# A change to a kernel

A Trainium2 kernel in Tile. Each change is traced through the code before it is run; then its result is given, and at the end why.

## The inputs

From the reference program:

~~~python
D_MODEL = 1024
BATCH = 1
SEQ = 256
DEPTH = 2
D_SSM = D_MODEL // 2
SSM_GROUP = 16
SSM_GROUPS = D_SSM // SSM_GROUP
SSM_STATE = 64
DT_MIN = 1e-3
DT_MAX = 1e-1
D_ATTN = D_MODEL - D_SSM
HEAD_DIM = 64
N_HEADS = D_ATTN // HEAD_DIM
MOBA_BLOCK = 256
MOBA_TOPK = 3
Q_CHUNK = 32
REL_BUCKETS = 32
REL_MAX_DIST = 128
CONV_WIDTH = 31
D_CONV = D_MODEL
FFN_HIDDEN = 2816
FFN_CONV_WIDTH = 3
N_EVEN = (DEPTH + 1) // 2
N_ODD = DEPTH // 2
EPS = 1e-6
_first_inputs = first_inputs
_narrow_inputs = first_inputs
GRID_W = 64
CTX_LEN = 256
N_MIXERS = 2
N_MLA = (DEPTH + 1) // 2
N_HYENA = DEPTH // 2
MLA_HEADS = 16
QK_NOPE = 64
QK_ROPE = 32
QK_DIM = QK_NOPE + QK_ROPE
V_HEAD = 64
Q_LORA = 512
KV_LORA = 256
ROPE_THETA = 10000.0
Q_BLOCK = 128
HY_BANDS = 16
HY_POS_DIM = 1 + 2 * HY_BANDS
HY_FILTER_HIDDEN = 64
HY_DECAY_SLOW = math.log(100.0) / 1.5
HY_DECAY_FAST = math.log(100.0) / 0.3
HY_FILTER_INIT = 0.02
D_FF = 2816
F32 = jnp.float32
_drawn_inputs = setup_inputs
def setup_inputs(seed=0):
    out = dict(first_inputs(seed))
    for name, value in second_inputs(seed + 1).items():
        if name != "x":
            out[name + "_2"] = value
    return out
def setup_inputs(seed=0):
    import zlib
    import numpy as np
    out = dict(_drawn_inputs(seed))
    spreads = {}
    factors = {'ctx_2': 8.0,
     'c_ctx_2': 8.0,
     'mod_b_2': 8.0,
     'norm_mix_g_2': 8.0,
     'norm_ffn_g_2': 22.964,
     'mla_w_dq_2': 8.0,
     'mla_g_q_2': 8.0,
     'mla_w_uq_2': 8.0,
     'mla_w_dkv_2': 6.514,
     'mla_g_kv_2': 8.0,
     'mla_w_uk_2': 8.0,
     'mla_w_uv_2': 6.418,
     'mla_w_o_2': 6.906,
     'hy_b_in_2': 8.0,
     'hy_conv_b_2': 8.0,
     'hy_f_b1_2': 4.041,
     'hy_f_freq1_2': 8.0,
     'hy_f_b2_2': 3.249,
     'hy_f_freq2_2': 8.0,
     'hy_decay_2': 4.539,
     'hy_b_out_2': 64.0,
     'ffn_conv_b_2': 61.019}
    for name, (base, spread) in spreads.items():
        noise = np.random.default_rng([zlib.crc32(name.encode()), seed]).standard_normal(out[name].shape)
        drawn = base * np.exp(spread * noise) if base else spread * noise
        out[name] = jnp.asarray(drawn.astype(out[name].dtype))
    for name, factor in factors.items():
        out[name] = (out[name] * factor).astype(out[name].dtype)
    return out
~~~

## The kernel

This version passes the check below. Parts that the changes do not touch are left out, as marked.

~~~python
import itertools
import math
from contextlib import ExitStack, contextmanager, nullcontext
from functools import partial
import numpy as np
import concourse.bass as bass
import concourse.tile as tile
from concourse import mybir
F32 = mybir.dt.float32
F32R = mybir.dt.float32r
I32 = mybir.dt.int32
AF = mybir.ActivationFunctionType
# ... lines 13 to 15 left out
P = 128
# ... lines 17 to 22 left out
TWO_PI = 2.0 * math.pi
# ... lines 24 to 38 left out
def constants():
# ... lines 40 to 46 left out
    ang = 2 * np.pi * (((2 * f[:, None] + 1) * t[None, :]) % 1024) / 1024
    c["hy_fre"], c["hy_fim"] = kt(np.cos(ang)), kt(np.sin(ang))
    ang = 2 * np.pi * (((2 * f[:, None] + 1) * (2 * t[None, :128] + 1)) % 2048) / 2048
# ... lines 50 to 54 left out
    ang = 2 * np.pi * (((2 * f[:, None] + 1) * (2 * t[None, :] + 1)) % 1024) / 1024
    cosm, sinm = np.cos(ang), np.sin(ang)
    f, n = np.arange(32), np.arange(32)
    ang = 2 * np.pi * (((2 * f[:, None] + 1) * (2 * n[None, :] + 1)) % 256) / 256
# ... lines 59 to 65 left out
    for n in (256, 64):
        ang = 2 * np.pi * (((2 * np.arange(n // 2)[:, None] + 1) * tau[None, :]) % (2 * n)) / (2 * n)
# ... lines 68 to 72 left out
    wpos = (2.0 * math.pi * np.arange(T, dtype=f32) / T).astype(f32)
# ... lines 74 to 86 left out
    cs, sn = np.cos(an).astype(np.float64).T, np.sin(an).astype(np.float64).T
# ... lines 88 to 121 left out
def pack(inp):
# ... lines 123 to 140 left out
    for nm in ("ssm_a_re", "ssm_a_im"):
        add(nm, i[nm][0].reshape(16, 2, 64).transpose(1, 2, 0).reshape(P, 16))
    ld = np.broadcast_to(i["ssm_log_dt"][0].reshape(16, 2, 1), (16, 2, 64))
    add("ssm_log_dt", ld.transpose(1, 2, 0).reshape(P, 16))
    for nm in ("ssm_b_re", "ssm_b_im"):
        add(nm, i[nm][0].reshape(16, 2, 64, 16).transpose(1, 2, 0, 3).reshape(P, 256))
    for nm in ("ssm_c_re", "ssm_c_im"):
        add(nm, i[nm][0].reshape(16, 2, 16, 64).transpose(1, 3, 0, 2).reshape(P, 256))
# ... lines 149 to 160 left out
    for nm in ("cm_b_in", "cm_dw_b", "cm_ln_g", "cm_ln_b", "cm_b_out"):
        add(nm, col(i[nm][0]))
# ... lines 163 to 181 left out
    for j, nm in enumerate(("hy_f_b1_2", "hy_f_freq1_2", "hy_f_b2_2", "hy_f_freq2_2")):
        h64[:64, j] = h64[64:, j] = i[nm][0]
# ... lines 184 to 236 left out
class Front:
    late, blocks = 5, 12
    def __init__(self, net, x, layer, gain, sh):
        self.net, self.x, self.layer, self.gain, self.sh = net, x, layer, gain, sh
        self.n, self.rest, self.held, self.r = 0, [], [], None
    def chunk(self, k):
# ... lines 243 to 246 left out
        if k == self.late:
# ... lines 248 to 251 left out
            s2 = self.sh[:, :, None].to_broadcast([P, DC, 2])
            net.split(self.zh[:, :, T:], self.zl[:, :, T:], s2)
        for k in ks:
            x, zh, zl = self.x[:, k, :], self.zh[:, k, :T], self.zl[:, k, :T]
            nc.scalar.activation(zh, x, AF.Copy, scale=self.g[:, k : k + 1])
            nc.vector.scalar_tensor_tensor(zl, x, self.g[:, k : k + 1], zh.bitcast(F32), op0=ALU.mult, op1=ALU.subtract)
# ... lines 258 to 269 left out
    def block(self, ps, wh, wl, evac):
# ... lines 271 to 274 left out
        if self.n == 0 or self.n == self.spread:
            with net.tc.issue_after(net.last.ins):
                r = next(self.stats)
# ... lines 278 to 285 left out
        for ps, evac in self.held:
# ... lines 287 to 292 left out
        self.held = []
        ks, self.rest = self.rest[:1], self.rest[1:]
        if ks:
            net.scaled(self.x, ks, self.r, self.g, self.sh, self.hi, self.lo)
class Net:
# ... lines 298 to 309 left out
        self.per = e(tc.tile_pool(name="per", bufs=1, reuse_waits="tile"))
        self.raw = e(tc.tile_pool(name="raw", bufs=5, reuse_waits="tile"))
        self.raws = [(self.raw, "raw")]
        self.mraw = e(tc.tile_pool(name="mraw", bufs=3, reuse_waits="tile"))
        self.hip = e(tc.tile_pool(name="hip", bufs=3, reuse_waits="tile"))
        self.lop = e(tc.tile_pool(name="lop", bufs=3, reuse_waits="tile"))
        self.tmp = e(tc.tile_pool(name="tmp", bufs=3, reuse_waits="tile"))
        self.ps = e(tc.tile_pool(name="ps", bufs=1, reuse_waits="tile", space=bass.MemoryType.PSUM))
        self.dram = e(tc.tile_pool(name="dram", bufs=1, reuse_waits="tile", space=bass.MemoryType.DRAM))
    def parall(self, name):
        t, w = next((t, w) for t, w in zip((self.p0, self.p1, self.p2), self.where) if name in w)
# ... lines 321 to 324 left out
    def banks(self, **rings):
        with self.tc.tile_pool(name="bk", bufs=1, reuse_waits="tile", space=bass.MemoryType.PSUM) as p:
            self.bk = p, rings
            yield
# ... lines 329 to 335 left out
        return self.ps.tile([P, 512], F32, name="sx", tag="sx", bufs=1)
    def t(self, shape, ring, bufs=None, dt=F32, pool=None):
        bufs = bufs or {"e": 4, "n": 5}.get(ring, 3)
# ... lines 339 to 342 left out
    def split(self, hi, lo, src):
        nc = self.nc
        nc.scalar.activation(hi, src, AF.Copy)
        return nc.vector.tensor_tensor(lo, src, hi.bitcast(F32), op=ALU.subtract)
# ... lines 347 to 349 left out
            return self.raw.tile([P, 1024], F32, name="raw")
# ... lines 351 to 353 left out
    def wsplit(self, src):
        nc = self.nc
        _, k, m = src.shape
        raw = self.room()
        nc.sync.dma_start(raw[:, : k * m].rearrange("p (k m) -> p k m", m=m), src)
        hi = self.hip.tile([P, 1024], F32R, name="hi")
# ... lines 360 to 406 left out
    def reduce_arg(self, out, x, shape, name, pool):
# ... lines 408 to 410 left out
        nc.vector.tensor_scalar(k, k, MAGIC, None, op0=ALU.subtract)
# ... lines 412 to 414 left out
        nc.vector.tensor_scalar(out, out, math.pi, -math.pi, op0=ALU.min, op1=ALU.max)
    def row(self, j):
        c = self.per.tile([P, D], F32, name="crow")
        self.nc.sync.dma_start(c, self.d["c_rows"][j : j + 1, :].to_broadcast([P, D]))
        self.nc.scalar.activation(c, c, AF.Silu)
        return c
    def dotted_with(self, layer, a, b, row, out):
        nc = self.nc
        for u in range(a, b):
            w = self.mraw.tile([P, D], F32, name="mraw")
# ... lines 425 to 429 left out
            yield
    def vectors(self, names):
        cs = self.per.tile([P, DC, 43], F32, name="cs")
        self.nc.vector.memset(cs, 0.0)
        for j, nm in enumerate(names):
            self.nc.scalar.activation(cs[:, :, 11 + 12 * j], self.parall(nm), AF.Silu)
        return cs
    def modulation(self, layer, blocks, cs, outs):
# ... lines 438 to 443 left out
        def product(g, wt, src, last=False):
            nc.tensor.matmul(acc[g * 32 : g * 32 + 32, :], wt, src, start=(g not in begun), stop=last)
            begun.add(g)
        n = 0
        for b in blocks:
            for k0 in range(0, 8, 2):
# ... lines 450 to 457 left out
                if k0 % 4 and n < 8 * len(blocks):
                    yield
# ... lines 460 to 466 left out
        for j, out in enumerate(outs):
# ... lines 468 to 472 left out
        yield
# ... lines 474 to 479 left out
    def dot(self):
        if next(self.dots[0][1], self) is self:
# ... lines 482 to 484 left out
    def step(self):
        if next(self.pending[0][1], self) is self:
# ... lines 487 to 500 left out
    def fill(self, n, after=None):
# ... lines 502 to 509 left out
    def behind(self, steps):
        with self.tc.issue_after(self.last.ins):
            return next(steps, steps) is not steps
# ... lines 513 to 517 left out
    def sums(self, st, c0, sq):
        for t in range(2):
            for i, q in enumerate(sq):
# ... lines 521 to 523 left out
    def rsqrt(self, v, n=2):
        nc = self.nc
        y, u = (self.t([P, n], nm + (str(n) if n > 2 else "")) for nm in ("ny", "nu"))
# ... lines 527 to 533 left out
    def spread(self, r, y):
        for t in range(2):
            self.nc.tensor.matmul(r[:, t * P : (t + 1) * P], y[:, t : t + 1].to_broadcast([P, P]), self.ident,
                                  start=True, stop=True)
    def stats(self, sq, dim):
# ... lines 539 to 543 left out
        yield last
        r = self.sx()
        self.spread(r, y)
        yield r[:, :T]
    def rstd(self, sq, dim, before=0, behind=0):
        steps = self.stats(sq, dim)
        self.fill(before, self.last)
        self.fill(behind, next(steps))
        return next(steps)
    def stats2(self, sq, sq2, r1):
# ... lines 554 to 563 left out
        yield None
# ... lines 565 to 568 left out
        yield r[:, :T]
    def sumsq(self, sq, src, k, n, scale=1.0, pool=None):
# ... lines 571 to 573 left out
        nc.scalar.activation(s, src, AF.Square, scale=scale)
# ... lines 575 to 580 left out
    def scaled(self, x, n, r, g, sh, hi, lo):
        nc = self.nc
        for k in range(n) if isinstance(n, int) else n:
            t = self.t([P, T], "n")
            nc.vector.scalar_tensor_tensor(t, x[:, k, :], g[:, k : k + 1], r, op0=ALU.mult, op1=ALU.mult)
            if sh is None:
                last = self.split(hi[:, k, :], lo[:, k, :], t)
            else:
                nc.scalar.activation(hi[:, k, :], t, AF.Identity, bias=sh[:, k : k + 1])
                last = nc.vector.scalar_tensor_tensor(lo[:, k, :], t, sh[:, k : k + 1], hi[:, k, :].bitcast(F32),
                                                      op0=ALU.add, op1=ALU.subtract)
        return last
    def operand(self):
        return (self.per.tile([P, DC, T], F32R, name="hh"), self.per.tile([P, DC, T], F32R, name="hl"))
    def norm(self, x, sq, g, sh, fill, r=None):
        if r is None:
            r = self.rstd(sq, D, *fill)
        hi, lo = self.operand()
        self.scaled(x, DC, r, g, sh, hi, lo)
# ... lines 600 to 618 left out
    def taps(self, z, w, j, b, src, offs):
        nc = self.nc
        nc.scalar.activation(z, src, AF.Identity, bias=b[:, j : j + 1], scale=w[0][:, j : j + 1])
        for k, o in enumerate(offs[1:], 1):
            a, s = (slice(-o, T), slice(0, T + o)) if o < 0 else (slice(0, T - o), slice(o, T))
            nc.vector.scalar_tensor_tensor(z[:, a], src[:, s], w[k][:, j : j + 1], z[:, a], op0=ALU.mult, op1=ALU.add)
    @contextmanager
    def more(self, bufs):
        with self.tc.tile_pool(name="raw2", bufs=bufs, reuse_waits="tile") as p:
            self.raws.append((p, "raw2"))
            self.hold = 5
            yield
            self.raws.pop()
    def down(self, w, hi, lo, evac, every=1.0, then=None):
# ... lines 633 to 639 left out
    def ffn1(self, l, x, hi, lo, g2, sq, sq2=None, pool=None, mid=None, front=None, at={}, then=None):
        nc, d = self.nc, self.d
        with self.tc.tile_pool(name=f"ffn{l}", bufs=1, reuse_waits="tile") as fp:
# ... lines 643 to 663 left out
    def ffn2(self, l, x, hi, lo, g2, sq, mid, front=None):
        nc, d = self.nc, self.d
        with self.tc.tile_pool(name=f"ffn{l + 2}", bufs=1, reuse_waits="tile") as fp:
# ... lines 667 to 686 left out
    def softmax_t(self, s, nk, pth, ptl, qt, pool):
# ... lines 688 to 690 left out
        p = s if pool is None else self.t([P, nk], f"sp{nk}", 2, pool=pool)
# ... lines 692 to 697 left out
        for k in range(nk // P):
            nc.tensor.transpose(tr[:, k * P : (k + 1) * P], p[:, k * P : (k + 1) * P], self.ident)
        v = tr[:, :nk].rearrange("p (k q) -> p k q", q=P)
        self.split(pth[:, : nk // P, qt * P : (qt + 1) * P], ptl[:, : nk // P, qt * P : (qt + 1) * P], v)
    def ssm_params(self, sp, spt):
        nc, d, dram = self.nc, self.d, self.dram
        G = 16
        v = nc.vector
        S = [P, G]
        def small(name):
            return spt.tile(S, F32, name=name)
        are, aim = self.parall("ssm_a_re"), self.parall("ssm_a_im")
# ... lines 710 to 712 left out
        v.tensor_tensor(lr, are, dt, op=ALU.mult)
# ... lines 714 to 716 left out
        sn, cs, ab = small("s_sn"), small("s_cs"), small("s_ab")
        nc.scalar.activation(sn, th, AF.Sin)
        v.scalar_tensor_tensor(ab, th, -1.0, th, op0=ALU.mult, op1=ALU.max)
        v.tensor_scalar(ab, ab, -1.0, math.pi / 2, op0=ALU.mult, op1=ALU.add)
        nc.scalar.activation(cs, ab, AF.Sin)
        pr = sp.tile([P, 14, G], F32, name="pr")
        pi = sp.tile([P, 14, G], F32, name="pi")
        v.memset(pr[:, 0, :], 1.0)
        v.memset(pi[:, 0, :], 0.0)
        v.tensor_tensor(pr[:, 1, :], mag, cs, op=ALU.mult)
        v.tensor_tensor(pi[:, 1, :], mag, sn, op=ALU.mult)
        def cmul(o, n, a, b):
            t1 = self.t([P, 4, G], "s_t1", 1, pool=spt)[:, :n, :]
            br_, bi_ = (q[:, b : b + 1, :].to_broadcast([P, n, G]) for q in (pr, pi))
            ar_, ai_ = pr[:, a : a + n, :], pi[:, a : a + n, :]
            v.tensor_tensor(pr[:, o : o + n, :], ar_, br_, op=ALU.mult)
            v.tensor_tensor(t1, ai_, bi_, op=ALU.mult)
            v.tensor_tensor(pr[:, o : o + n, :], pr[:, o : o + n, :], t1, op=ALU.subtract)
            v.tensor_tensor(pi[:, o : o + n, :], ar_, bi_, op=ALU.mult)
            v.tensor_tensor(t1, ai_, br_, op=ALU.mult)
            v.tensor_tensor(pi[:, o : o + n, :], pi[:, o : o + n, :], t1, op=ALU.add)
# ... lines 738 to 745 left out
        v.tensor_scalar(nr, pr[:, 1, :], 1.0, None, op0=ALU.subtract)
        v.tensor_tensor(den, are, are, op=ALU.mult)
# ... lines 748 to 750 left out
        v.tensor_tensor(cr, nr, are, op=ALU.mult)
        v.tensor_tensor(t, pi[:, 1, :], aim, op=ALU.mult)
        v.tensor_tensor(cr, cr, t, op=ALU.add)
        v.tensor_tensor(cr, cr, den, op=ALU.mult)
        v.tensor_tensor(ci, pi[:, 1, :], are, op=ALU.mult)
        v.tensor_tensor(t, nr, aim, op=ALU.mult)
        v.tensor_tensor(ci, ci, t, op=ALU.subtract)
# ... lines 758 to 760 left out
        bbr = spt.tile([P, G, 32], F32, name="bbr")
        bbi = spt.tile([P, G, 32], F32, name="bbi")
        nc.gpsimd.memset(bbr, 0.0)
        nc.gpsimd.memset(bbi, 0.0)
        bc = lambda a: a[:, :, None].to_broadcast([P, G, 16])
        t2 = self.t([P, G, 16], "s_t2", 1, pool=spt)
        v.tensor_tensor(bbr[:, :, :16], bc(cr), bre, op=ALU.mult)
        v.tensor_tensor(t2, bc(ci), bim, op=ALU.mult)
        v.tensor_tensor(bbr[:, :, :16], bbr[:, :, :16], t2, op=ALU.subtract)
        v.tensor_tensor(bbi[:, :, :16], bc(cr), bim, op=ALU.mult)
        v.tensor_tensor(t2, bc(ci), bre, op=ALU.mult)
        v.tensor_tensor(bbi[:, :, :16], bbi[:, :, :16], t2, op=ALU.add)
        prr = spt.tile([P, 8, G], F32, name="prr")
        pir = spt.tile([P, 8, G], F32, name="pir")
        for k in range(8):
            nc.scalar.activation(prr[:, k, :], pr[:, 7 - k, :], AF.Copy)
            nc.scalar.activation(pir[:, k, :], pi[:, 7 - k, :], AF.Copy)
        qr = sp.tile([P, G, 9, 16], F32, name="qr")
        qi = sp.tile([P, G, 9, 16], F32, name="qi")
        def outer(o1, o2, n, pr, pi, yr, yi, sign, g0):
            gs = slice(g0, g0 + 4)
            sh = [P, 4, n, 16]
            pw = lambda q: q[:, 0:n, gs].rearrange("p n g -> p g n")[:, :, :, None].to_broadcast(sh)
            vv = lambda q: q[:, gs, None, :16].to_broadcast(sh)
            x = self.t([P, 4, 9, 16], "stt", 1, pool=spt)[:, :, :n, :]
            v.tensor_tensor(o1, pw(pr), vv(yr), op=ALU.mult)
            v.tensor_tensor(x, pw(pi), vv(yi), op=ALU.mult)
            v.tensor_tensor(o1, o1, x, op=ALU.subtract)
            v.tensor_tensor(o2, pw(pr), vv(yi), op=ALU.mult)
            v.tensor_tensor(x, pw(pi), vv(yr), op=ALU.mult)
            if sign > 0:
                v.tensor_tensor(o2, o2, x, op=ALU.add)
            else:
                v.scalar_tensor_tensor(o2, o2, -1.0, x, op0=ALU.mult, op1=ALU.subtract)
        tt_ = sp.tile([P, G, 2, 2, 64], F32, name="tt_")
        for g0 in range(0, G, 4):
            yield
            t1 = [self.t([P, 4, 8, 16], f"st1{n}", 2, pool=spt) for n in range(2)]
            outer(t1[0], t1[1], 8, prr, pir, bbr, bbi, 1, g0)
            for n in range(2):
                tr = self.ring("s")
                for g in range(4):
                    nc.tensor.transpose(tr[:, g * P : (g + 1) * P], t1[n][:, g].rearrange("p r h -> p (r h)"), self.ident)
                nc.scalar.activation(tt_[:, g0 : g0 + 4, :, n, :], tr.rearrange("p (g a m) -> p g a m", g=4, a=2), AF.Copy)
        for g0 in range(0, G, 4):
            yield
            outer(qr[:, g0 : g0 + 4], qi[:, g0 : g0 + 4], 9, pr, pi, cre, cim, -1, g0)
        yield
        kt = spt.tile([P, 8, P], F32, name="ktab")
        for par in range(2):
            ps = self.ring("s")
            r = slice(par * 64, par * 64 + 64)
            for s in range(4):
                for q in range(4):
                    gp = 4 * s + q
                    o = ps[q * 32 : q * 32 + 32, s * P : (s + 1) * P]
                    for n, (bb, qq) in enumerate(((bbr, qr), (bbi, qi))):
                        nc.tensor.matmul(o, bb[r, gp, :], qq[r, gp, 0:8, :].rearrange("p r h -> p (r h)"),
                                         start=(n == 0), stop=(n == 1), tile_position=(par * 64, q * 32))
            nc.scalar.activation(kt[:, 4 * par : 4 * par + 4, :].rearrange("p s m -> p (s m)"), ps, AF.Copy)
        dk = spt.tile([P, 8, 16], F32, name="dk")
        i16 = spt.tile([P, 16], F32, name="i16")
        nc.sync.dma_start(i16, d["k_i16"])
        v.tensor_tensor(dk, i16[:, None, :].to_broadcast([P, 8, 16]),
                        self.parall("ssm_dk")[:, :, None].to_broadcast([P, 8, 16]), op=ALU.mult)
        v.tensor_tensor(kt[:, :, 0:16], kt[:, :, 0:16], dk, op=ALU.add)
        kd = dram.tile([8, 4, 16, P], F32, name="kd")
        for q in range(4):
            nc.gpsimd.dma_start(kd[:, q, :, :].rearrange("s h m -> h s m"), kt[q * 32 : q * 32 + 16, :, :])
        kmat = sp.tile([P, 32, P], F32, name="kmat")
        nc.gpsimd.memset(kmat, 0.0)
        for j in range(8):
            nc.gpsimd.dma_start(kmat[j * 16 : j * 16 + 16, :, j * 16 :],
                              kd.rearrange("s q h m -> h (s q) m")[:, :, : (8 - j) * 16])
        self.ssm_t = dict(pr=pr, pi=pi, qr=qr, qi=qi, tt=tt_, kmat=kmat)
        yield
    def ssm_blocks(self, sp, ut):
        nc, v = self.nc, self.nc.vector
        us = sp.tile([P, 8, 8, 16], F32, name="us")
        for j0 in range(0, 8, 4):
            ps = self.ax()
            for j in range(4):
                for q in range(4):
                    nc.tensor.matmul(ps[q * 32 : q * 32 + 32, j * P : (j + 1) * P], ut[:, q, j0 + j :: 8], self.ident,
                                     start=True, stop=True)
            nc.scalar.activation(us[:, :, j0 : j0 + 4, :].rearrange("p s j h -> p j s h"),
                                 ps.rearrange("p (j s h) -> p j s h", j=4, s=8), AF.Copy)
        u2 = sp.tile([P, 8, 4, 32], F32, name="u2")
        for s0 in range(0, 8, 4):
            ps = self.ax()
            for s in range(4):
# ... lines 852 to 858 stand in the diff
        G = 16
        ug = lambda g: u2[:, g % 8, g // 8, :]
        wt = sp.tile([P, 2, 4, P], F32, name="wt", tag="ut")
        for par in range(2):
            ps = self.sx()
            for s in range(4):
                for q in range(4):
                    gp = 4 * s + q
                    nc.tensor.matmul(ps[q * 32 : q * 32 + 32, s * P : (s + 1) * P], ug(2 * gp + par),
                                     t["tt"][:, gp, par].rearrange("p n m -> p (n m)"), start=True, stop=True)
            nc.scalar.activation(wt[:, par].rearrange("p s m -> p (s m)"), ps, AF.Copy)
        X = sp.tile([P, 2, G, 33], F32, name="X")
        v.memset(X[:, :, :, 0:1], 0.0)
        for n in range(2):
            ps = self.sx()
            for par in range(2):
                for s in range(4):
                    nc.tensor.matmul(ps[par * 64 : par * 64 + 64, s * P : (s + 1) * P],
                                     wt[:, par, s, n * 64 : n * 64 + 64], self.ident, start=True, stop=True)
            nc.scalar.activation(X[:, n, :, 1:], ps.rearrange("p (g b) -> p g b", b=32), AF.Copy)
        tx = sp.tile([P, 2, 2, G, 8, 3], F32, name="tx", tag="tt_")
        X4 = X[:, :, :, 1:].rearrange("p n g (m i) -> p n g m i", i=4)
        def step(dst, src, k0, nk):
# ... lines 882 to 894 stand in the diff
            s = 1 << k
# ... lines 896 to 901 stand in the diff
        t, X = self.ssm_t, self.ssm_x
        ug = lambda g: u2[:, g % 8, g // 8, :]
        ys = sp.tile([P, 8, 8, 16], F32, name="ys", tag="us")
        for par in range(2):
            ps = self.sx()
            r = slice(par * 64, par * 64 + 64)
            for s in range(4):
                for n in range(3):
                    for q in range(4):
                        gp = 4 * q + s
                        o = ps[q * 32 : q * 32 + 32, s * P : (s + 1) * P]
                        if n == 0:
                            nc.tensor.matmul(o, ug(2 * gp + par), t["kmat"][:, 16 * par + gp, :], start=True, stop=False)
                        else:
                            w = t["qr"] if n == 1 else t["qi"]
                            nc.tensor.matmul(o, X[r, n - 1, gp, 0:32], w[r, gp, 1:9, :].rearrange("p r h -> p (r h)"),
                                             start=False, stop=(n == 2), tile_position=(par * 64, q * 32))
            nc.scalar.activation(ys[:, :, par::2, :], ps.rearrange("p (s i h) -> p i s h", s=4, i=8), AF.Copy)
        y = sp.tile([P, 4, T], F32, name="y", tag="ut")
        yi = y.rearrange("p q (b i) -> p i q b", i=8)
        for i0 in range(0, 8, 4):
            tr = self.sx()
            for i in range(4):
                nc.tensor.transpose(tr[:, i * P : (i + 1) * P], ys[:, i0 + i].rearrange("p s h -> p (s h)"), self.ident)
            nc.scalar.activation(yi[:, i0 : i0 + 4], tr.rearrange("p (i q b) -> p i q b", i=4, q=4), AF.Copy)
        yc = sp.tile([P, 4, T], F32, name="yc", tag="u2")
        yhl = sp.tile([P, 2, 4, T], F32R, name="yhl", tag="kmat")
        yh, yl = yhl[:, 0], yhl[:, 1]
        for c in range(0, 4, 2):
            cc = slice(c, c + 2)
            q = yc[:, cc]
            nc.scalar.activation(q, y[:, cc], AF.Square)
            v.tensor_scalar(q, q, 0.044715, 1.0, op0=ALU.mult, op1=ALU.add)
            v.tensor_tensor(q, q, y[:, cc], op=ALU.mult)
            nc.scalar.activation(q, q, AF.Tanh, scale=math.sqrt(2.0 / math.pi))
            v.scalar_tensor_tensor(q, q, 1.0, y[:, cc], op0=ALU.add, op1=ALU.mult)
            self.split(yh[:, cc], yl[:, cc], q)
        return yc, yh, yl
    def layer_ab(self, x, hi, lo, g1, sq, sp, u2, vals, front):
        nc, d = self.nc, self.d
        v = nc.vector
        with self.tc.tile_pool(name="ab", bufs=1, reuse_waits="tile") as ap, self.banks(mm=2, s=2, ax=1, o=1):
            big = sp.tile([P, 12 * T], F32R, name="at", tag="tt_")
            at = big[:, : 8 * T].rearrange("p (i c t) -> p i c t", i=2, c=4)
            side = [big[:, o * T : o * T + T] for o in range(8, 12)]
            gb = ap.tile([P, 4], F32, name="gb")
            v.tensor_scalar(gb, self.parall("glu_b"), 0.5, None, op0=ALU.mult)
            def qk(c):
                o = [[side[2 * m + i] if c % 2 else self.t([P, T], f"qk{m}{i}", 1, F32R, ap) for i in range(2)] for m in range(2)]
                turned = lambda a: a.rearrange("p (t q) -> p t q", q=P)[:, :, ::-1]
                def evac(m, acc):
                    if m < 8:
                        self.split(*(turned(a) for a in o[0]), acc.rearrange("p (t q) -> p t q", q=P))
                    else:
# ... lines 956 to 965 stand in the diff
                    with self.tc.issue_after(self.last.ins):
                        yc, yh, yl = self.ssm_out(sp, ap, u2)
            ch, cl = self.operand()
            def evac_glu(m, acc):
                th = self.t([P, T], "e")
                nc.scalar.activation(th, acc, AF.Tanh, scale=0.25, bias=gb[:, m : m + 1])
                y = self.t([P, T], "e")
                v.scalar_tensor_tensor(y, th, 1.0, yc[:, m, :], op0=ALU.add, op1=ALU.mult)
                nc.scalar.activation(ch[:, m, :], y, AF.Copy, scale=0.25)
                v.scalar_tensor_tensor(cl[:, m, :], y, 0.25, ch[:, m, :].bitcast(F32), op0=ALU.mult, op1=ALU.subtract)
            self.linear(d["glu_w"], range(4), yh, yl, evac_glu)
            self.need(0)
            part = lambda a, i: lambda k: a[:, k, :] if k < 4 else at[:, i, k - 4, :]
            self.down(d["ab_out"], part(ch, 0), part(cl, 1), self.residual(x, g1, sq, front=front))
    def moba_heads(self, c, qk, vals, at, ap):
        nc = self.nc
        v = nc.vector
        tiles = ((0, P), (P, T))
        bias = [self.bias_rows(2 * c + e, ap) for e in range(2)]
        s = [self.ring("s") for _ in range(2)]
        for qt, (c0, nk) in enumerate(tiles):
            for i, (a, b) in enumerate(((0, 0), (1, 0), (0, 1))):
                for e in range(2):
                    r = slice(e * 64, e * 64 + 64)
                    nc.tensor.matmul(s[e][:, c0 : c0 + nk], qk[0][a][r, qt * P : qt * P + P], qk[1][b][r, :nk],
                                     start=(i == 0), stop=(i == 2))
        pt = []
        for e in range(2):
            sb = self.t([P, 384], "ssb", 3, pool=ap)
            m, sm, ri = (self.t([P, 2], n, 4) for n in ("smax2", "ssum2", "sinv2"))
            for qt, (c0, nk) in enumerate(tiles):
                v.scalar_tensor_tensor(sb[:, c0 : c0 + nk], s[e][:, c0 : c0 + nk], 0.125, bias[e][:, T - nk :],
                                       op0=ALU.mult, op1=ALU.add)
                v.tensor_reduce(m[:, qt : qt + 1], sb[:, c0 : c0 + nk], axis=AX.X, op=ALU.max, negate=True)
                nc.scalar.activation(sb[:, c0 : c0 + nk], sb[:, c0 : c0 + nk], AF.Exp, bias=m[:, qt : qt + 1],
                                     accum_out=sm[:, qt : qt + 1])
            v.reciprocal(ri, sm)
            for qt, (c0, nk) in enumerate(tiles):
                v.tensor_scalar(sb[:, c0 : c0 + nk], sb[:, c0 : c0 + nk], ri[:, qt : qt + 1], None, op0=ALU.mult)
            tr = self.ax()
            for k in range(3):
                nc.tensor.transpose(tr[:, k * P : (k + 1) * P], sb[:, k * P : (k + 1) * P], self.ident)
            p = self.t([P, 384], "pt", 2, pool=ap)
            nc.scalar.activation(p.rearrange("p (k q) -> p k q", q=P)[:, :, ::-1],
                                 tr[:, :384].rearrange("p (k q) -> p k q", q=P), AF.Copy)
            pt.append(p)
        o = self.ring("o")[:, :T]
        for kt, qs, ps in ((0, slice(0, T), slice(0, T)), (1, slice(P, T), slice(T, 384))):
            for e in range(2):
                nc.tensor.matmul(o[e * 64 : e * 64 + 64, qs], vals[:, kt, c * P + e * 64 : c * P + e * 64 + 64], pt[e][:, ps],
                                 start=(kt == 0), stop=(kt == 1))
        self.split(at[:, 0, c, :], at[:, 1, c, :], o)
    def bias_table(self, bp):
        nc, d = self.nc, self.d
        oh = bp.tile([33, 384], F32, name="oh")
        rb = bp.tile([33, 8], F32, name="rb")
        nc.sync.dma_start(oh, d["k_bucket"])
        nc.sync.dma_start(rb, d["relb"])
        ps = self.sx()
        nc.tensor.matmul(ps[:8, :384], rb, oh, start=True, stop=True)
        ln = bp.tile([8, 384], F32, name="ln")
        nc.scalar.activation(ln, ps[:8, :384], AF.Copy)
        self.bd = self.dram.tile([8, 384], F32, name="bd")
        nc.scalar.dma_start(self.bd, ln)
    def bias_rows(self, h, pool):
        t = self.t([P, T], "bias", 3, pool=pool)
        src = self.bd[h]
        ap = bass.AP(tensor=src.tensor, offset=src.offset, ap=[[1, P], [1, T]])
        self.nc.scalar.dma_start(t, ap)
        return t
    def turn_pairs(self, out, j, a, pool):
        nc, v = self.nc, self.nc.vector
        eo = self.t([P, T], "eo", 2, pool=pool)
        v.tensor_tensor(eo[:, :P], a[:, :P], a[:, : P - 1 : -1], op=ALU.add)
        v.tensor_tensor(eo[:, P:], a[:, :P], a[:, : P - 1 : -1], op=ALU.subtract)
        tr = self.ax()
        for t in range(2):
            nc.tensor.transpose(tr[:, t * P : (t + 1) * P], eo[:, t * P : (t + 1) * P], self.ident)
        nc.scalar.activation(out[:, :, j * P : (j + 1) * P], tr[:, :T].rearrange("p (t c) -> p t c", c=P), AF.Copy)
    def cm_filter(self, cp):
# ... lines 1046 to 1056 left out
        yield
# ... lines 1058 to 1064 left out
        yield cf, cg, H
    def layer_cm(self, x, hi, lo, g1, sq, cmf, front):
        nc, d = self.nc, self.d
        v = nc.vector
        with self.tc.tile_pool(name="cm", bufs=1, reuse_waits="tile") as cp:
            cf, cg, H = cmf
            db, db2, bm = (cp.tile([P, n], F32, name=nm) for nm, n in (("cmdb", 8), ("cmdb2", 8), ("cmbm", 1)))
# ... lines 1072 to 1074 left out
            v.tensor_scalar(db, self.parall("cm_dw_b"), bm, None, op0=ALU.subtract)
# ... lines 1076 to 1081 left out
            def pair(j):
# ... lines 1083 to 1085 left out
                def val(m, acc):
# ... lines 1087 to 1091 left out
                    v.tensor_tensor(au[:32, cc], at[:32, 0, cc], at[:32, 1, cc], op=ALU.subtract)
# ... lines 1093 to 1099 left out
            for n, (a, b) in enumerate(parts):
                s = slice(a, b)
                vr, vi, vs = (self.mm()[:, : b - a] for _ in range(3))
                for i, (q, x_) in enumerate(((vr, at[:, 1, s]), (vi, at[:, 0, s]), (vs, au[:, s]))):
                    last = nc.tensor.matmul(q, cf[:, i, :], x_, start=True, stop=True)
                for i, p, q, sign in ((0, vr, vi, -1.0), (1, vi, vr, 1.0)):
                    t1 = self.t([P, 512], "dt", 3, pool=cp)[:, : b - a]
                    v.tensor_tensor(Y[:, i, s], H[:, 0, s], p, op=ALU.mult)
                    v.tensor_tensor(t1, H[:, 1, s], q, op=ALU.mult)
                    v.scalar_tensor_tensor(Y[:, i, s], t1, sign, Y[:, i, s], op0=ALU.mult, op1=ALU.add,
# ... lines 1110 to 1125 left out
            for j in range(8):
# ... lines 1127 to 1135 left out
                v.scalar_tensor_tensor(z[:, j, : P - 1 : -1], ps[:, P:T], db2[:, j : j + 1], od, op0=ALU.add, op1=ALU.subtract)
# ... lines 1137 to 1146 left out
    def kv_latent(self, hi, lo, ckh, ckl, pe, half, kv, pool=None, acc=None):
# ... lines 1148 to 1157 left out
        yield
        stats = self.stats(sq, 256)
        next(stats)
        yield
        self.scaled(kv, 2, next(stats), self.parall("g_kv"), None, ckh[:, :, s], ckl[:, :, s])
        yield
    def ctx_operand(self, cxp, ch, cl, modc):
# ... lines 1165 to 1167 left out
        sh = modc[:, 0:8]
# ... lines 1169 to 1173 left out
        yield
# ... lines 1175 to 1179 left out
        yield
        with self.tc.issue_after(self.last.ins):
            r = next(stats)
        for k in range(DC):
            t = self.t([P, T], "n2", pool=cxp)
            nc.vector.scalar_tensor_tensor(t, cx[k], g[:, k : k + 1], r, op0=ALU.mult, op1=ALU.mult)
            nc.scalar.activation(ch[:, k, :], t, AF.Identity, bias=sh[:, k : k + 1])
            nc.vector.scalar_tensor_tensor(cl[:, k, :], t, sh[:, k : k + 1], ch[:, k, :].bitcast(F32),
                                           op0=ALU.add, op1=ALU.subtract)
        yield
    def layer_mla(self, x, hi, lo, g1, sq, ckh, ckl, pe, final, front):
        nc, d = self.nc, self.d
        v = nc.vector
        with self.tc.tile_pool(name="mla", bufs=1, reuse_waits="tile") as mp:
            turn = itertools.cycle(("mm", "s"))
            both = lambda: self.ring(next(turn))
# ... lines 1196 to 1202 left out
            next(latent)
# ... lines 1204 to 1227 left out
            with self.tc.issue_after(self.last.ins):
                r = next(qst)
# ... lines 1230 to 1251 left out
            def scores(j, qq):
                out = []
                for i in range(2):
                    k = (2 * j + i) % 4
                    for qt in range(2):
# ... lines 1257 to 1261 left out
                        p = self.t([P, 512], "sp", 4, pool=mp)
# ... lines 1263 to 1312 left out
    def hy_filters(self, fp, hp, H):
# ... lines 1314 to 1336 left out
        nc.sync.dma_start(dec, d["hy_decay"].to_broadcast([P, D]))
        v.scalar_tensor_tensor(dec, dec, -1.0, dec, op0=ALU.mult, op1=ALU.max)
        fre, fim = (hp.tile([P, 2, T], F32, name=nm) for nm in ("fre", "fim"))
        nc.sync.dma_start(fre, d["k_hy_fre"])
        nc.sync.dma_start(fim, d["k_hy_fim"])
        yield
        cur, w = z, w1
        for n in range(2):
# ... lines 1345 to 1352 left out
            yield
        net = b
        for t in range(2):
            win = fp.tile([P, D], F32, name="win")
            nc.scalar.activation(win, dec, AF.Exp, scale=tt[:, t : t + 1])
            for n in range(2):
                s = slice(n * 512, n * 512 + 512)
                pf, pb = self.ax(), self.ax()
                for i, q in enumerate((pf, pb)):
# ... lines 1362 to 1368 left out
                v.tensor_tensor(hd[:, t, s], f, b, op=ALU.subtract)
                if t == 0:
                    v.tensor_tensor(hs[:1, 0, s], hs[:1, 0, s], skip[:, s], op=ALU.add)
                yield
        for n in range(2):
            s = slice(n * 512, n * 512 + 512)
            for i, (m, m0, src) in enumerate(((fre, 0, hs), (fre, P, hs), (fim, 0, hd), (fim, P, hd))):
                ps = self.ax()
                for k in range(2):
                    nc.tensor.matmul(ps, m[:, k, m0 : m0 + P], src[:, k, s], start=(k == 0), stop=(k == 1))
                nc.scalar.activation(H[:, i, s], ps, AF.Copy)
                yield
    def layer_hy(self, x, hi, lo, g1, sq, hyp, H, front):
        nc, d = self.nc, self.d
        v = nc.vector
        with self.tc.tile_pool(name="hy", bufs=1, reuse_waits="tile") as hp:
# ... lines 1385 to 1394 left out
            def conv(dst, j, acc):
                z = self.t([P, T], "e")
                nc.scalar.activation(z, acc, AF.Identity, bias=self.par("hy_b_in", j))
                self.taps(dst, w, j, cb, z, (0, -1, 1))
# ... lines 1399 to 1414 left out
            hx = hyf.enter_context(self.tc.tile_pool(name="hx", bufs=1, reuse_waits="tile"))
            x1 = hx.tile([P, 8, T], F32, name="x1")
            Y = hyp.tile([P, 4, D], F32, name="Y", tag="hsd")
            def part(n, f):
# ... lines 1419 to 1423 left out
                for q, a, b, op in ((f, pa, pb, ALU.add), (2 + f, pb, pa, ALU.subtract)):
                    t1 = self.t([P, 512], "dt", 3, pool=hx)
                    v.tensor_tensor(Y[:, q, s], hr, a, op=ALU.mult)
                    v.tensor_tensor(t1, hi_, b, op=ALU.mult)
                    v.tensor_tensor(Y[:, q, s], Y[:, q, s], t1, op=op)
# ... lines 1429 to 1434 left out
            for j in range(8):
# ... lines 1436 to 1444 left out
                v.tensor_tensor(y[:, : P - 1 : -1], pa, od, op=ALU.subtract)
# ... lines 1446 to 1450 left out
    def run(self, out):
        nc, d, per = self.nc, self.d, self.per
# ... lines 1453 to 1458 left out
        cs = self.vectors(("c",))
# ... lines 1460 to 1465 left out
        with self.tc.tile_pool(name="sp", bufs=1, reuse_waits="tile") as sp:
            ut = sp.tile([P, 4, T], F32, name="ut")
            with self.tc.tile_pool(name="spt", bufs=1, reuse_waits="tile") as spt, self.banks(mm=4, ax=1, s=1):
# ... lines 1469 to 1477 left out
                params = self.ssm_params(sp, spt)
                next(params)
                with self.tc.issue_after(self.chain.ins):
                    next(params)
                hi, lo = self.operand()
                g = per.tile([P, DC], F32, name="a00")
                with self.tc.manual_schedule(engines={nc.sync.engine}):
                    for half in range(2):
# ... lines 1486 to 1499 left out
                        with self.tc.issue_after(last.ins):
                            for _ in range((2, 1)[half]):
                                next(params)
                for m in range(4):
                    nc.scalar.activation(ut[:, m, :], acc[m][:, :T], AF.Copy)
                u2 = self.ssm_blocks(sp, ut)
                self.bias_table(spt)
                vals = sp.tile([P, 2, 512], F32, name="vals")
# ... lines 1508 to 1525 left out
            self.layer_ab(x, hi, lo, six(0, 2), sq, sp, u2, vals, f)
# ... lines 1527 to 1539 left out
        def mid():
            self.need(2)
            with self.tc.issue_after(self.last.ins):
                cmf.extend(next(cm))
        self.ffn1(0, x, f, None, six(0, 5), sq, mid=mid, front=f2, at={8: lambda: next(cm)})
# ... lines 1545 to 1559 left out
        with self.tc.tile_pool(name="lat", bufs=1, reuse_waits="tile") as lat:
# ... lines 1561 to 1568 left out
            with self.tc.tile_pool(name="cx", bufs=1, reuse_waits="tile") as cxp:
# ... lines 1570 to 1572 left out
                def context():
# ... lines 1574 to 1577 left out
                    next(latent)
# ... lines 1579 to 1584 left out
                with self.more(4):
                    self.ffn1(1, x, f, None, six(1, 5), sq, sq2, lat, context, f2, {j: lambda: next(ctx) for j in (15, 17, 18)}, latent)
# ... lines 1587 to 1609 left out
        with self.tc.tile_pool(name="hyH", bufs=1, reuse_waits="tile") as hyp:
# ... lines 1611 to 1628 left out
        for k in range(0, DC, 2):
            c = o[:, k : k + 2, :]
            v.tensor_tensor(c, c, r[:, None, :].to_broadcast([P, 2, T]), op=ALU.mult)
# ... lines 1632 to 1647 left out
~~~

## The check

Each version is built for the chip and then run in the instruction-level simulator with its race detector on. The run must end, and the outputs must be finite and agree with the reference within bounds. A version can fail by a data race, a semaphore race, a deadlock, NaN or inf, wrong values, a read of memory that it has not written, or a refusal by the build. The simulator fills memory that was never written with NaN and refuses most reads of bytes that still belong to an earlier tile. Tile gives a tile its slot at its first write; tiles of one tag take their slots in the order in which the code first writes them, while other ready work may be reordered; a deadlock over slots is found when the kernel is built. The race detector takes semaphore waits and drains, with what follows from them, as order. Queue order serves between TensorE's matmuls and transposes, except in the row-tile case below; on another engine it does not order a compute instruction's write after an earlier compute instruction's read, whatever the distance. It also counts as data races, when nothing orders them, two engines on one PSUM bank and 32-partition quadrant, reads included; two matmuls from different row tiles of one tiling mode into one bank and quadrant; and two Pool instructions in which different Q7 cores both read or both write the same 16 partitions, the cores being counted from each operand's start partition. A wait on an engine's compute instruction covers its earlier compute instructions. Most reads of SBUF or PSUM bytes last written under another tensor's name are refused, padding included.

## Change 1, to the kernel above

~~~diff
--- before.py
+++ after.py
@@ -852,7 +852,7 @@
                 nc.tensor.transpose(ps[:, s * P : (s + 1) * P], us[:, s0 + s].rearrange("p j h -> p (j h)"), self.ident)
             nc.scalar.activation(u2[:, s0 : s0 + 4].rearrange("p s q b -> p (s q b)"), ps, AF.Copy)
         return u2
-    def ssm(self, sp, u2):
+    def ssm(self, sp, ap, u2):
         nc, d, dram = self.nc, self.d, self.dram
         v = nc.vector
         t = self.ssm_t
@@ -882,13 +882,14 @@
             _, _, _, nm, _ = dst.shape
             sh = [P, G, nm, nk]
             pw = lambda q: q[:, k0 : k0 + nk, :].rearrange("p k g -> p g k")[:, :, None, :]
-            t1, t2 = tx[:, 0, :, :, :nm, :nk], tx[:, 1, :, :, :nm, :nk]
-            for n in range(2):
-                v.tensor_tensor(t1[:, n], src[:, n].to_broadcast(sh), pw(t["pr"]).to_broadcast(sh), op=ALU.mult)
-                v.tensor_tensor(t2[:, n], src[:, 1 - n].to_broadcast(sh), pw(t["pi"]).to_broadcast(sh), op=ALU.mult)
-            for n in range(2):
-                v.tensor_tensor(dst[:, n], dst[:, n], t1[:, n], op=ALU.add)
-                v.tensor_tensor(dst[:, n], dst[:, n], t2[:, n], op=ALU.subtract if n == 0 else ALU.add)
+            for n, e in enumerate((v, nc.gpsimd)):
+                t1, t2 = (tx[:, n, i, :, :nm, :nk] for i in range(2))
+                e.tensor_tensor(t1, src[:, n].to_broadcast(sh), pw(t["pr"]).to_broadcast(sh), op=ALU.mult)
+                e.tensor_tensor(t2, src[:, 1 - n].to_broadcast(sh), pw(t["pi"]).to_broadcast(sh), op=ALU.mult)
+                e.tensor_tensor(t1, t1, t2, op=ALU.subtract if n == 0 else ALU.add)
+            for n, e in enumerate((v, nc.gpsimd)):
+                e.tensor_tensor(dst[:, n], dst[:, n], tx[:, n, 0, :, :nm, :nk], op=ALU.add)
+        yield
         for i in range(1, 4):
             step(X4[:, :, :, :, i : i + 1], X4[:, :, :, :, i - 1 : i], 8, 1)
         for k in range(3):
@@ -896,6 +897,7 @@
             step(X4[:, :, :, s:, 3:4], X4[:, :, :, : 8 - s, 3:4], 11 + k, 1)
         step(X4[:, :, :, 1:, 0:3], X4[:, :, :, :7, 3:4], 8, 3)
         self.ssm_x = X
+        yield
     def ssm_out(self, sp, ap, u2):
         nc, dram = self.nc, self.dram
         v = nc.vector
@@ -956,10 +958,13 @@
                         self.split(*o[1], acc)
                 self.linear(d["ab_in"], [4 + c, 8 + c], hi, lo, evac)
                 return o
-            self.ssm(sp, u2)
+            states = self.ssm(sp, ap, u2)
+            next(states)
             cur = qk(0)
             for c in range(4):
                 nxt = qk(c + 1) if c < 3 else None
+                if c == 0:
+                    next(states)
                 self.moba_heads(c, cur, vals, at, ap)
                 cur = nxt
                 if c == 1:
~~~

### Trace

1. The diff, hunk by hunk.
- `def ssm(self, sp, ap, u2)`: a new parameter `ap`. With the yields below, `ssm` becomes a generator.
- `step`: the scratch `tx` ([P, 2, 2, G, 8, 3], pool `sp`, tag `tt_`) is indexed `tx[:, n, i]` instead of `tx[:, i]` then `[:, n]`. The n=0 work stays on `v`, the n=1 work goes to `nc.gpsimd`. The products are combined in scratch before one add into `dst`.
- A `yield` before the first `step` call, and a `yield` after `self.ssm_x = X`.
- `layer_ab`: `self.ssm(sp, u2)` becomes `states = self.ssm(sp, ap, u2)` and `next(states)`. A second `next(states)` comes at c == 0, after `qk(1)` and before `moba_heads(0)`.

2. Parameter and generator protocol. The printed body of `ssm` has no use of `ap`, so it is harmless. The first `next` runs up to the yield ahead of the loop `for i in range(1, 4)`, and the second runs up to the final yield. Neither call exhausts the generator, so no StopIteration arises. `self.ssm_x` is set at c == 0, and `ssm_out` reads it at c == 1, so Python finds it. Closed.

3. Arithmetic of `step`. For n=0: t1 = src0·pr, t2 = src1·pi, t1 = t1 − t2, dst0 += t1. For n=1: t1 = src1·pr, t2 = src0·pi, t1 = t1 + t2, dst1 += t1. That is the complex product, with the signs that the removed lines had. Shapes in the first trip, i=1: `dst` is X4[..., 1:2], so nm=8, nk=1 and sh=[P,16,8,1]; `tx[:, n, i, :, :8, :1]` is [P,16,8,1]. The middle scan with k=1 has s=2: nm=6, `dst` is m 2..7 and `src` is m 0..5. The last call has nm=7, nk=3, k0=8, and powers 8..10 of the 14 in `pr`. All are in bounds, with a partition dim and three free dims.

4. Do the two engines collide in place? In the scans `dst` m s..7 and `src` m 0..7−s overlap. Both engines' products are traced before either add, so `v`'s write of dst[:, 0] has a write-after-read dependency on Pool's t2 read of src[:, 0], and Pool's add on dst[:, 1] one on `v`'s t2 read. Tile records such dependencies from tile accesses and emits the semaphores. The scratch is split by n, so each engine has its own halves. Closed as far as these lines go.

5. Is Pool allowed here? `X`, `tx`, `pr` and `pi` are `sp` tiles, all SBUF; the Trainium skill's GPSIMD page bars Pool only from PSUM. Every operand starts at partition 0 and covers 128 partitions, so core k always has partitions 16k to 16k+15. The skill's warning concerns reading partitions that a different core wrote in the preceding instruction; here the same core rereads its own. No different cores share a 16-partition group. Closed.

6. The moved first write of `tx`. The tag `tt_` in `sp` has one slot (`bufs=1`) and three tiles on the printed lines: `tt_` from `ssm_params`, `tx` from `ssm`, and `big` from `layer_ab` (`big = sp.tile([P, 12 * T], F32R, name="at", tag="tt_")`). A slot is given at first write, not at the `tile()` call. In the old code the `step` calls ran inside `self.ssm(sp, u2)`, so the first write order was tt_, tx, big. What is the order now?

7. Before the first yield: `wt`, `X` and its memset, and the four transposing copies. `t["tt"]` has its last read in the matmuls that fill `wt`. `tx` is only named; `step` is only defined. No write to `tx` takes place, so `tx` has no slot yet.

8. Next, `qk(0)`. With c=0, `c % 2` is 0, so all four operand tiles come from `self.t([P, T], f"qk{m}{i}", 1, F32R, ap)`. `big` is untouched.

9. Loop c=0: `nxt = qk(1)`. With c=1, `o = [[side[2 * m + i] ...` takes all four entries from `side`, and `side = [big[:, o * T : o * T + T] for o in range(8, 12)]`. So `evac` writes `big`: for m < 8 through `self.split(*(turned(a) for a in o[0]), ...)`, otherwise through `self.split(*o[1], acc)`. The body of `linear` is left out, but `qk` returns `o` as the finished operand and the evacuations belong to this call. This is the first write to `big`, and it takes the one `tt_` slot (3072 fp32 per partition, in a slot sized for the 4096 of `tt_`) once `t["tt"]` is released.

10. Only then comes `next(states)`, whose first instruction is `e.tensor_tensor(t1, ...)` with t1 in `tx`. That is the first write to `tx`, so `tx` queues behind `big` for the same slot. The first write order is now tt_, big, tx.

11. When is `big` released? A release depends on all of a tile's accessors. Those of `big` include `moba_heads` at c=1 reading `side`, every `self.split(at[:, 0, c, :], at[:, 1, c, :], o)` for c=0..3, `qk(3)` writing `side` again, and the final `self.down(d["ab_out"], part(ch, 0), part(cl, 1), ...)`, where `part` reads `at[:, i, k - 4, :]` for k ≥ 4.

12. Does that last accessor need `tx`? For k < 4 `down` reads `ch` and `cl`. `evac_glu` writes them from `yc` and from the linear over `yh`, `yl`. `ssm_out` makes those from `ys`, whose matmuls read `X[r, n - 1, gp, 0:32]`, and `X` there is the result of the adds `e.tensor_tensor(dst[:, n], dst[:, n], tx[:, n, 0, ...])`. So the chain is: tx's first write waits for big's release; big's release waits for `down`; `down` accumulates over `ch`; `ch` waits for `X`; `X` waits for `tx`. It is a cycle.

13. Could reordering break it? Other ready work may move, but tiles of one tag keep their code order of first write, so `tx` cannot go ahead of `big`. Even apart from the `ch` path, the later work on `big` stands behind the `step` instructions on the in-order VectorE queue: moba's `tensor_reduce` for c=0 is traced after them. The single slot admits no second tile. The cycle holds on any schedule.

14. Other tags: `wt` and `y` on `ut`, `ys` on `us`, `yc` on `u2` and `yhl` on `kmat` keep their places in the order. The PSUM users of `ssm` all stay before the first yield. No fault is found there.

15. Weighing. The arithmetic, the operands and the split over VectorE and Pool hold up. The moved first write puts `tx` behind `big` on a one-slot tag, while the release of `big` needs the result made through `tx`. This is certain on every schedule and precedes any run, since a deadlock over slots shows when the kernel is built. The forecast is a deadlock.

Verdict before the run: it deadlocks (chance of passing: 4 in 100).

### Result

The version deadlocked.

~~~text
DeadlockException: Deadlock detected!
Tile cs_5976 (needed by I-5977, InstMemset from kernel.py::433) is waiting for a slot of tag 'cs' (without tag= or offset=, a tile's tag is its name) of pool 'per' (bufs=1); all of that tag's slots are held by cs_85.
Tile crow_7934 (needed by I-7935, InstDMACopy from kernel.py::418) is waiting for a slot of tag 'crow' (without tag= or offset=, a tile's tag is its name) of pool 'per' (bufs=1); all of that tag's slots are held by crow_879.
Tile tx_955 (needed by I-1121, InstTensorTensor from kernel.py::887) is waiting for a slot of tag 'tt_' of pool 'sp' (bufs=1); all of that tag's slots are held by at_893.
Tile sx_1446 (needed by I-1447, InstMatmult from kernel.py::916) is waiting for a slot of tag 'sx' (without tag= or offset=, a tile's tag is its name) of pool 'ps' (bufs=1); all of that tag's slots are held by sx_1396.
Tile mraw_1929 (needed by I-1930, InstDMACopy from kernel.py::425) is waiting for a slot of tag 'mraw' (without tag= or offset=, a tile's tag is its name) of pool 'mraw' (bufs=3); all of that tag's slots are held by mraw_1783, mraw_1853, mraw_1890.
Tile raw_1934 (needed by I-1935, InstDMACopy from kernel.py::358) is waiting for a slot of tag 'raw' (without tag= or offset=, a tile's tag is its name) of pool 'raw' (bufs=5); all of that tag's slots are held by raw_1786, raw_1790, raw_1829, raw_1857, raw_1894.
Tile hi_1831 (needed by I-1833, InstActivation from kernel.py::345) is waiting for a slot of tag 'hi' (without tag= or offset=, a tile's tag is its name) of pool 'hip' (bufs=3); all of that tag's slots are held by hi_1736, hi_1761, hi_1806.
If the tiles on a line above must be live at the same time, raise bufs= for their tag or give some of them another tag.
  line 1647, in kernel: with tile.TileContext(nc, schedule_with_timeline_sim=True) as tc:
~~~

## Trying a fix

Steps 9 to 12 found this fault. `tx_955`, needed by the `tensor_tensor` of line 887, waits for the one slot of tag `tt_` in `sp`, held by `at_893`, the tile `big`. The repair can give the scratch slots apart from `tt_`; `us` and `ut` are spent by then.

~~~diff
--- before.py
+++ after.py
@@ -877,5 +877,5 @@
                                      wt[:, par, s, n * 64 : n * 64 + 64], self.ident, start=True, stop=True)
             nc.scalar.activation(X[:, n, :, 1:], ps.rearrange("p (g b) -> p g b", b=32), AF.Copy)
-        tx = sp.tile([P, 2, 2, G, 8, 3], F32, name="tx", tag="tt_")
+        tx = [sp.tile([P, 2, G, 8, 3], F32, name=f"tx{n}", tag=tag) for n, tag in enumerate(("us", "ut"))]
         X4 = X[:, :, :, 1:].rearrange("p n g (m i) -> p n g m i", i=4)
         def step(dst, src, k0, nk):
@@ -884,10 +884,10 @@
             pw = lambda q: q[:, k0 : k0 + nk, :].rearrange("p k g -> p g k")[:, :, None, :]
             for n, e in enumerate((v, nc.gpsimd)):
-                t1, t2 = (tx[:, n, i, :, :nm, :nk] for i in range(2))
+                t1, t2 = (tx[n][:, i, :, :nm, :nk] for i in range(2))
                 e.tensor_tensor(t1, src[:, n].to_broadcast(sh), pw(t["pr"]).to_broadcast(sh), op=ALU.mult)
                 e.tensor_tensor(t2, src[:, 1 - n].to_broadcast(sh), pw(t["pi"]).to_broadcast(sh), op=ALU.mult)
                 e.tensor_tensor(t1, t1, t2, op=ALU.subtract if n == 0 else ALU.add)
             for n, e in enumerate((v, nc.gpsimd)):
-                e.tensor_tensor(dst[:, n], dst[:, n], tx[:, n, 0, :, :nm, :nk], op=ALU.add)
+                e.tensor_tensor(dst[:, n], dst[:, n], tx[n][:, 0, :, :nm, :nk], op=ALU.add)
         yield
         for i in range(1, 4):
~~~

The orders become `us`, `tx0`, `ys` and `ut`, `wt`, `tx1`, `y`. Each earlier tile has its last printed reader before the scans, and `ys` and `y` come after them, so no wait turns back. Each scratch tile holds 768 fp32 against slots of 1024, so SBUF does not grow. What remains is a fault that the deadlock hid, in the Pool operands or the ordering of the two engines; step 5 speaks against the first. Chance of passing: 88 in 100.

The patched version passed the check.

The run confirms that the build ends and the check passes, on no chip. The patch cures the fault for the check: the scratch leaves `tt_`, so no slot wait turns back on `big`. The split over VectorE and Pool and the late resumption stay. The new waits of `ys` and `y` on the scratch close no cycle, since both already depend on `X`, whose last adds are the last readers of the scratch. No other printed place needs mending.

## Why change 1 failed

The rule that decides the case comes from the statement of the check: a slot is given at the first write, and tiles of one tag are first written in the order of the code. With the one slot of `tt_`, from `bufs=1` in the code, a tile that comes earlier must be releasable without the result of a later one. Before the change, `self.ssm(sp, u2)` ran every `step` call ahead of `qk(1)`, so `tx` was used up before `big` was first written.

On a chip. The build stops while the instructions are being ordered, so no program exists and nothing reaches a chip.

The trace in hindsight. The forecast of the trace was right, and steps 9 to 12 decided it. The message confirms both the holder and the waiter.

One sentence of step 13 is false: it says that, even apart from the `ch` path, the later work on `big` stands behind the `step` instructions on the VectorE queue. That queue is filled in the order that Tile chooses, other ready work may be moved ahead, and moba's `tensor_reduce` for c=0 needs neither `tx` nor `X`. The cycle rests on the `ch` path and on the order of first writes alone, which is enough. Step 7 speaks of four transposing copies, but only the two into `X` copy products with `self.ident`; the two into `wt` copy products of `u2` and `t["tt"]`. Nothing rests on that. Step 4 is loose on one point: in the scans `dst` and `src` overlap for s=1 and s=2, but not for s=4, where they are m 4..7 and m 0..3; its conclusion does not change.

Step 9 rested partly on `linear`, whose body is left out; the result settles that `big` did take the slot first. Steps 11 and 12 rest in the same way on `down`, whose body is left out too: that its last reads of `at` wait for `ch` is inferred from the one accumulation over both parts. The message names `big` as the holder but not the accessor that keeps it. Steps 3 to 5, on the arithmetic and the Pool operands, were not run in the version that deadlocked. The patched version keeps those operations with the scratch in two other tiles, and it passed.

To carry over. When a function is split into a generator and its later part is resumed after other work, list the first writes of every tile on each tag that has fewer slots than tiles in the new order, and check whether the slot that a later tile needs can be released without the result of that later tile.
